# A change to a kernel

A Trainium2 kernel in Tile. Each change is traced through the code before it is run; then its result is given, and at the end why.

## The inputs

From the reference program:

~~~python
D_MODEL = 1024
BATCH = 1
SEQ = 256
DEPTH = 1
MIX_DIM = D_MODEL
HEAD_DIM = 64
ATTN_DIM = MIX_DIM // 2
N_ATTN_HEADS = ATTN_DIM // HEAD_DIM
POOL_DIM = MIX_DIM - ATTN_DIM
POOL_WINDOWS = (2, 4, 8, 16)
N_POOL_GROUPS = len(POOL_WINDOWS)
POOL_GROUP_DIM = POOL_DIM // N_POOL_GROUPS
Q_BLOCK = 128
IN_DIM = POOL_DIM + 3 * ATTN_DIM + N_ATTN_HEADS
N_EXPERT_GROUPS = 4
EXPERTS_PER_GROUP = 8
TOP_K = 2
D_EXPERT = D_MODEL // 2
PLE_DIM = 256
EPS = 1e-6
kernel_name = "hybrid_pool_fox_hmoe_ple"
_drawn_inputs = setup_inputs
def setup_inputs(seed: int = 0) -> dict:
    key = jax.random.key(seed)
    ks = jax.random.split(key, 24)
    L, D, H = DEPTH, D_MODEL, N_ATTN_HEADS
    G, E, F = N_EXPERT_GROUPS, EXPERTS_PER_GROUP, D_EXPERT
    nrm = lambda k, shape, fan_in: jax.random.normal(k, shape, jnp.float32) * (fan_in ** -0.5)
    gain = lambda k, shape: 1.0 + 0.02 * jax.random.normal(k, shape, jnp.float32)
    return {
        "x": jax.random.normal(ks[0], (BATCH, SEQ, D), jnp.float32),
        "p": jax.random.normal(ks[1], (L, BATCH, SEQ, PLE_DIM), jnp.float32),
        "g_mix": gain(ks[2], (L, D)),
        "w_in": nrm(ks[3], (L, D, IN_DIM), D),
        "b_f": jnp.linspace(1.0, 4.0, H, dtype=jnp.float32)[None, :] + 0.1 * jax.random.normal(ks[4], (L, H), jnp.float32),
        "w_pool": nrm(ks[5], (L, N_POOL_GROUPS, POOL_GROUP_DIM, POOL_GROUP_DIM), POOL_GROUP_DIM),
        "s_pool": gain(ks[6], (L, POOL_DIM)),
        "w_out": nrm(ks[7], (L, MIX_DIM, D), MIX_DIM),
        "g_ffn": gain(ks[8], (L, D)),
        "w_grp": nrm(ks[9], (L, D, G), D),
        "b_grp": 0.01 * jax.random.normal(ks[10], (L, G), jnp.float32),
        "w_rt": nrm(ks[11], (L, D, G * E), D),
        "b_rt": 0.01 * jax.random.normal(ks[12], (L, G * E), jnp.float32),
        "w_e_gate": nrm(ks[13], (L, G, E, D, F), D),
        "w_e_up": nrm(ks[14], (L, G, E, D, F), D),
        "w_e_down": nrm(ks[15], (L, G, E, F, D), F),
        "g_ple": gain(ks[16], (L, D)),
        "w_ple_gate": nrm(ks[17], (L, D, D), D),
        "w_ple_proj": nrm(ks[18], (L, PLE_DIM, D), PLE_DIM),
        "g_final": gain(ks[19], (D,)),
    }
def setup_inputs(seed=0):
    import zlib
    import numpy as np
    out = dict(_drawn_inputs(seed))
    spreads = {}
    factors = {'s_pool': 2.706,
     'b_grp': 8.0,
     'b_rt': 17.559,
     'g_ple': 64.0,
     'g_final': 8.009,
     'g_ffn': 3.869}
    for name, (base, spread) in spreads.items():
        noise = np.random.default_rng([zlib.crc32(name.encode()), seed]).standard_normal(out[name].shape)
        drawn = base * np.exp(spread * noise) if base else spread * noise
        out[name] = __import__('jax').numpy.asarray(drawn.astype(out[name].dtype))
    for name, factor in factors.items():
        out[name] = (out[name] * factor).astype(out[name].dtype)
    return out
~~~

## The kernel

This version passes the check below. Parts that the changes do not touch are left out, as marked.

~~~python
from contextlib import ExitStack
import concourse.bass as bass
import concourse.tile as tile
from concourse import mybir
from concourse.masks import make_identity
from concourse._compat import with_exitstack
F32 = mybir.dt.float32
F32R = mybir.dt.float32r
BF = mybir.dt.bfloat16
I32 = mybir.dt.int32
U32 = mybir.dt.uint32
AF = mybir.ActivationFunctionType
# ... lines 13 to 20 left out
def layer_kernel(ctx, tc, x, p, g_mix, w_in, b_f, w_pool, s_pool, w_out, g_ffn, w_grp, b_grp,
# ... lines 22 to 27 left out
    const = ctx.enter_context(tc.tile_pool(name="const", bufs=1))
    big = ctx.enter_context(tc.tile_pool(name="big", bufs=1))
    wk = ctx.enter_context(tc.tile_pool(name="wk", bufs=1))
    st = ctx.enter_context(tc.tile_pool(name="st", bufs=1))
    psA = ctx.enter_context(tc.tile_pool(name="psA", bufs=2, space=PSUM))
    psB = ctx.enter_context(tc.tile_pool(name="psB", bufs=4, space=PSUM))
    def acc(name):
        return psA.tile([128, 512], F32, tag="acc", name=name)
    def tb_(name):
# ... lines 37 to 40 left out
        return big.tile([128, 2048], dt, tag=f"R{i}", name=name)
    def halves(ids, name, rows):
        ts = [big.tile([128, 1024], F32, tag=f"R{i}", name=f"{name}{z}")
              .rearrange("p (k c) -> p k c", k=rows // 2) for z, i in enumerate(ids)]
        return ts, lambda r: ts[r // (rows // 2)][:, r % (rows // 2), :]
    def quarter(i, name, dt=F32):
        return big.tile([128, 1024], dt, tag=f"Q{i}", name=name)
# ... lines 48 to 57 left out
    w_v = [t for kh in range(2) for t in halves((f"{8 + kh}a", f"{8 + kh}b"), f"w_v{kh}", 4)[0]]
    def load_v(k2):
        nc.sync.dma_start(w_v[k2], win_v[:, 2 * k2:2 * k2 + 2, 1536:2048])
# ... lines 61 to 64 left out
    for k2 in range(4):
        load_v(k2)
    wf = quarter(3, "wf")[:, 0:64].rearrange("p (k c) -> p k c", k=8)
    nc.sync.dma_start(wf, win_v[:, :, 2048:2056])
    sprow = quarter(1, "sprow")[0:4, 0:128]
    nc.sync.dma_start(sprow, s_pool[0].rearrange("(g p) -> g p", p=128))
    w_u = by_cols(10, "w_u", 0)
    rows = const.tile([1, 44], F32, name="rows")
    nc.sync.dma_start(rows[:, 0:8], b_f)
    nc.sync.dma_start(rows[:, 8:12], b_grp)
    nc.sync.dma_start(rows[:, 12:44], b_rt)
# ... lines 76 to 80 left out
    gf = const.tile([128, 8], F32, name="gf")
    nc.sync.dma_start(gf, g_ffn[0].rearrange("(p k) -> p k", k=8))
# ... lines 83 to 128 left out
    def sumsq(dst, src, name):
        junk = wk.tile([128, src.shape[1]], BF, tag="b", bufs=2, name=name)
        return nc.scalar.activation(junk, src, AF.Square, scale=D ** -0.5, accum_out=dst)
# ... lines 132 to 143 left out
    for k2 in range(4):
        pieces.append((f"v{k2}", w_v[k2]))
# ... lines 146 to 183 left out
    slot1 = const.tile([128, 32], F32, name="slot1")
    nc.gpsimd.iota(slot1, pattern=[[1, 32]], base=1, channel_multiplier=0,
# ... lines 186 to 209 left out
    def x_transposes(tb, kh):
        pt = (tb_ if kh else acc)(f"at{tb}{kh}")
        for k4 in range(4):
            nc.tensor.transpose(pt[:, k4 * 128:(k4 + 1) * 128], X[:, tb, 4 * kh + k4::8], ident)
        return pt.rearrange("p (k t) -> p k t", k=4), wk.tile([128, 4, 128], F32, tag="a", bufs=3, name=f"a32{tb}{kh}")
    def x_gain(ats, tb, kh):
        pt, a32 = ats[tb, kh]
        nc.vector.tensor_tensor(a32, pt, gm[:, 4 * kh:4 * kh + 4, None].to_broadcast([128, 4, 128]), op=ALU.mult)
    def x_split(ats, tb, kh, eng=nc.vector):
        r = (slice(None), slice(4 * kh, 4 * kh + 4), slice(tb * 128, (tb + 1) * 128))
        nc.scalar.copy(aTh[r], ats[tb, kh][1])
        eng.tensor_tensor(aTl[r], ats[tb, kh][1], aTh[r].bitcast(F32), op=ALU.subtract)
# ... lines 222 to 225 left out
    def v_step(k2, tb):
        wh, wl = ready[f"v{k2}"]
        ts = slice(tb * 128, (tb + 1) * 128)
        for kk in range(2):
            k = 2 * k2 + kk
            mm3(ps_v[tb], (aTh[:, k, ts], aTl[:, k, ts]), (wh[:, kk, :], wl[:, kk, :]), k == 0, k == 7)
    spin = tb_("spin")
    for i in range(8):
        nc.tensor.matmul(spin[:, 0:128], lhsT=ones, rhs=ones, start=True, stop=True)
    ats = {(tb, kh): x_transposes(tb, kh) for kh in range(2) for tb in range(2)}
# ... lines 236 to 256 left out
    wfs = quarter(2, "wfs", F32R)[:, 0:128].rearrange("p (k z c) -> p k z c", z=2, k=8)
# ... lines 258 to 267 left out
    for tb in range(2):
        nc.scalar.activation(V[:, tb, :], ps_v[tb], AF.Copy, scale=r1[:, tb:tb + 1])
    psf = tb_("ps_f")
# ... lines 271 to 274 left out
    psb = tb_("ps_b")
    nc.tensor.matmul(psb[:, :44], lhsT=ones[0:1, :], rhs=rows, start=True, stop=True)
    split_upto(6)
    dg = wk.tile([128, 2, 128], F32, tag="k", bufs=3, name="dg")
    for tb in range(2):
        nc.vector.tensor_scalar(dg[:, tb, :], ident, r1[:, tb:tb + 1], None, op0=ALU.mult)
    fT = wk.tile([16, T], F32, tag="k", bufs=3, name="fT")
# ... lines 282 to 295 left out
    cTh = [quarter(z, f"cTh{z}", F32R).rearrange("p (m t) -> p m t", m=4) for z in range(2)]
    cTl = [quarter(2, "cTl0", F32R).rearrange("p (m t) -> p m t", m=4)]
# ... lines 298 to 308 left out
    def pool_map(g):
        ps = bankB(f"ps_y{g}")
        nc.tensor.matmul(ps[:, :T], lhsT=wpl[:, g, :], rhs=U[:, g, :], start=True, stop=True)
        nc.scalar.activation(cTh[0][:, g, :], ps[:, :T], AF.Copy, scale=sp[:, g:g + 1])
# ... lines 313 to 315 left out
    pss = tb_("ps_s")
    nc.tensor.transpose(pss[:, 0:4], sprow, ident[0:4, 0:4])
    psr = tb_("ps_r")
    for tb in range(2):
        nc.tensor.matmul(psr[:, tb * 128:(tb + 1) * 128], lhsT=ones, rhs=dg[:, tb, :], start=True, stop=True)
    rB = wk.tile([128, T], F32, tag="k", bufs=3, name="rB")
# ... lines 322 to 327 left out
    LF = wk.tile([128, 2, 4, 32], F32, tag="k", bufs=3, name="LF")
    nc.gpsimd.memset(LF, 0.0)
    warm = st.tile([1, 1], F32, name="warm")
    psz = tb_("ps_z")
# ... lines 332 to 352 left out
    fe_b = fe[:, :, None, :].to_broadcast([128, 2, 4, 8])
    fm_b = fm[:, :, None, :].to_broadcast([128, 2, 4, 8])
# ... lines 355 to 359 left out
    psc = tb_("ps_c")
# ... lines 361 to 364 left out
    chi = wk.tile([128, T], F32R, tag="k", bufs=3, name="chi")
# ... lines 366 to 369 left out
    def bias_rows(name, tag, hi, lo, one):
        c = wk.tile([128, T], F32R, tag=tag, name=name)
# ... lines 372 to 382 left out
    def scores(hp):
        S = [acc(f"S{2 * hp + s}") for s in range(2)]
# ... lines 385 to 403 left out
        for s in range(2):
            Pm = wk.tile([128, 384], F32, tag="a", bufs=3, name=f"P{2 * hp + s}")
# ... lines 406 to 419 left out
    def p_transposes(hp, Ps):
        pts = []
        for s in range(2):
            pt = tb_(f"pt{2 * hp + s}")
            for b in range(3):
                nc.tensor.transpose(pt[:, b * 128:(b + 1) * 128], Ps[s][:, b * 128:(b + 1) * 128], ident)
            PT = wk.tile([128, 384], F32, tag="b", bufs=2, name=f"PT{2 * hp + s}")
# ... lines 427 to 429 left out
    def values(hp, pts):
        if hp == 0:
            cTl.append(big.tile([128, 1024], F32R, tag="R5b", name="cTl1").rearrange("p (m t) -> p m t", m=4))
        po = tb_(f"pv{hp}")
# ... lines 434 to 473 left out
    for h in range(2):
        nc.gpsimd.tensor_tensor(wr[:, h], wr[:, h], gfn[:, h, :, None].to_broadcast([128, 4, 36]), op=ALU.mult)
# ... lines 476 to 490 left out
    oq0 = wk.tile([128, 2, 128], F32, tag="c0", name="oq0")
    orr0 = wk.tile([128, 2, 128], F32, tag="c1", name="or0")
# ... lines 493 to 501 left out
    def half_transposes(tb, dh):
        pt = tb_(f"tt{tb}{dh}")
        for k in range(4):
            nc.tensor.transpose(pt[:, k * 128:(k + 1) * 128], chunk(tb, dh, k), ident)
        if dh == 0:
            tTs[tb] = quarter(0, f"tT{tb}").rearrange("p (h k t) -> p h k t", h=2, k=4)
        nc.scalar.copy(tTs[tb][:, dh], pt.rearrange("p (k t) -> p k t", k=4))
    def half_logits(tb, dh, ks=range(4)):
        if tb not in psls:
            psls[tb] = acc(f"ps_l{tb}")
# ... lines 512 to 516 left out
    def choose_group(tb):
# ... lines 518 to 521 left out
        nc.vector.scalar_tensor_tensor(goh[:, tb, :], L[:, tb, 0:4], gmx[:, t1], grev,
                                       op0=ALU.is_equal, op1=ALU.mult)
        nc.vector.tensor_reduce(gfi[:, t1], goh[:, tb, :], axis=AX.X, op=ALU.max)
        nc.vector.scalar_tensor_tensor(ML[:, tb, :].rearrange("p (g e) -> p g e", g=4),
                                       goh[:, tb, :, None].to_broadcast([128, 4, 8]), gfi[:, t1],
                                       L[:, tb, 4:36].rearrange("p (g e) -> p g e", g=4),
                                       op0=ALU.subtract, op1=ALU.add)
    def choose_experts(tb):
        nc.vector.max(tv[:, tb, :], ML[:, tb, :])
        nc.vector.max_index(ti[:, tb, :], tv[:, tb, :], ML[:, tb, :])
        nc.vector.tensor_tensor(oh[:, tb], ti[:, tb, 0:2, None].to_broadcast([128, 2, 32]),
                                iou[:, None, :].to_broadcast([128, 2, 32]), op=ALU.is_equal)
    def count(tb):
        pcs = pcss[tb] = acc(f"ps_cs{tb}")
# ... lines 536 to 540 left out
    def first_slots(tb):
# ... lines 542 to 546 left out
        nc.vector.tensor_tensor(e4(oq0[:, tb, :]), pcss[tb][:, 0:4, None].to_broadcast([128, 4, 32]),
                                slot1[:, None, :].to_broadcast([128, 4, 32]), op=ALU.is_equal)
        yield
        nc.vector.tensor_tensor(e4(orr0[:, tb, :]), e4(oq0[:, tb, :]),
                                selr[:, :, None].to_broadcast([128, 4, 32]), op=ALU.mult)
# ... lines 552 to 554 left out
    def first_gather(tb, ks):
        for k in ks:
            if k not in g0:
                g0[k] = tb_(f"g0{k}") if k in (4, 5) else bankB(f"g0{k}")
            nc.tensor.matmul(g0[k][:, 0:128], lhsT=X[:, tb, k::8], rhs=orr0[:, tb, :],
                             start=tb == 0, stop=tb == 1)
    def first_gain(ks):
        for k in ks:
            if k % 2:
                nc.scalar.activation(xgs[0][:, k, :], g0[k][:, 0:128], AF.Copy, scale=gf[:, k:k + 1])
            else:
                nc.vector.tensor_scalar(xgs[0][:, k, :], g0[k][:, 0:128], gf[:, k:k + 1], None, op0=ALU.mult)
# ... lines 567 to 608 left out
    xgs, sws = {}, {}
    xgs[0] = quarter(0, "xg0").rearrange("p (k s) -> p k s", k=8)
# ... lines 611 to 626 left out
    def combine_weights():
# ... lines 628 to 635 left out
        nc.vector.tensor_tensor(comb, oh[:, :, 0, :], w1[:, :, None].to_broadcast([128, 2, 32]), op=ALU.mult)
        comb2 = st.tile([128, 2, 32], F32, tag="ML", name="comb2")
        nc.vector.tensor_tensor(comb2, oh[:, :, 1, :], w2[:, :, None].to_broadcast([128, 2, 32]), op=ALU.mult)
# ... lines 639 to 641 left out
    def token_places():
        for tb in range(2):
            nc.vector.tensor_scalar(gsel[:, tb, :], goh[:, tb, :], gfi[:, tb:tb + 1], None, op0=ALU.is_equal)
        pct = tb_("ps_ct")
# ... lines 646 to 663 left out
        nc.vector.tensor_scalar(aux[:, :, :, 0], tok[:, :, None].to_broadcast([128, 2, 4]), fit, None, op0=ALU.mult)
        nc.vector.tensor_scalar(aux[:, :, :, 1], ones[:, 0:8].rearrange("p (b g) -> p b g", b=2), fit, None,
                                op0=ALU.mult)
        nc.vector.tensor_copy(aux[:, :, :, 2], r2[:, :, None].to_broadcast([128, 2, 4]))
# ... lines 668 to 674 left out
    def stream(name, src):
        i = queue.pop(0)
        rows = src.shape[1]
        if isinstance(i, tuple):
            ts, row = halves(i, name, rows)
            for z, t in enumerate(ts):
                nc.sync.dma_start(t, src[:, z * rows // 2:(z + 1) * rows // 2, :])
            return i, row
        w = region(i, name).rearrange("p (k c) -> p k c", k=rows)
# ... lines 684 to 690 left out
    def load_first(z):
        t = quarter(3 - z, f"w_first{z}").rearrange("p (k f) -> p k f", k=2)
        nc.sync.dma_start(t, wg_v[0, :, 2 * z:2 * z + 2, :])
        first[z] = t
    def load_last():
        gu, dn, used = {}, {}, []
        for j in range(2):
            e = NE - 2 + j
            for kh in range(2):
                for nm, v in (("g", wg_v), ("u", wu_v)):
                    i, gu[nm, j, kh] = stream(f"w{nm}{e}{kh}", v[e, :, 4 * kh:4 * kh + 4, :])
# ... lines 702 to 707 left out
                    dn[j, h] = lambda c, w=w: w[:, c // 2, c % 2, :]
                else:
                    dn[j, h] = stream(f"wd{e}{h}", wd_v[e, :, h])[1]
        queue.extend(used)
        return gu, dn
    def load_pair(pi):
        if pi == NE // 2 - 1:
            return load_last()
        es = (2 * pi, 2 * pi + 1)
        gu, dn, used = {}, {}, []
        for kh in range(2):
            for nm, v in (("g", wg_v), ("u", wu_v)):
                for j, e in enumerate(es):
                    if (nm, e, kh) == ("g", 0, 0):
                        load_first(0)
                        gu[nm, j, kh] = lambda r: first[r // 2][:, r % 2, :]
                        continue
                    i, gu[nm, j, kh] = stream(f"w{nm}{e}{kh}", v[e, :, 4 * kh:4 * kh + 4, :])
                    used.append(i)
                    if (nm, e, kh) == ("u", 3, 0):
                        load_first(1)
        for ch in range(2):
            for j, e in enumerate(es):
                if (e, ch) == (3, 0):
                    extra = quarter(1, "wd_extra")
                    nc.sync.dma_start(extra, wd_v[e, :, 0, 0, :])
                    i = queue.pop(0)
                    rest = big.tile([128, 1024], F32, tag=f"R{i[0]}", name="wd_rest")
                    nc.sync.dma_start(rest, wd_v[e, :, 0, 1, :])
                    dn[j, ch] = lambda r: rest if r else extra
                else:
                    i, dn[j, ch] = stream(f"wd{e}{ch}", wd_v[e, :, ch])
                used.append(i)
        if pi == 0:
            used[0:2] = [("8a", "9a"), ("8b", "9b")]
        queue.extend(used)
        return gu, dn
    Xc, auxc, rowi, smalls, ocs = {}, {}, {}, {}, {}
    def small(g):
        if g not in smalls:
            smalls[g] = st.tile([128, 9], F32, name=f"small{g}")
        return smalls[g]
    def in_group(g):
        pg_ = wk.tile([128, 2, 128], F32, tag="c0", name=f"ing{g}")
        for tb in range(2):
            nc.vector.tensor_scalar(pg_[:, tb, :], place1, place[:, tb, g:g + 1], None, op0=ALU.is_equal)
        return pg_
    def compact(g):
        pg_ = in_group(g)
        pa = tb_(f"aux{g}p")
        for tb in range(2):
            nc.tensor.matmul(pa[:, 0:19], lhsT=pg_[:, tb, :], rhs=aux[:, tb, g, :], start=tb == 0, stop=tb == 1)
        auxc[g] = st.tile([128, 19], F32, tag="auxc", bufs=2, name=f"auxc{g}")
        nc.vector.tensor_copy(auxc[g], pa[:, 0:19])
        Xc[g] = xrows[g % 2]
        for dh in range(2):
            px = tb_(f"xc{g}{dh}")
            ds = slice(dh * 512, (dh + 1) * 512)
            for tb in range(2):
                nc.tensor.matmul(px, lhsT=pg_[:, tb, :], rhs=X[:, tb, ds], start=tb == 0, stop=tb == 1)
            nc.scalar.copy(Xc[g][:, ds], px)
    def row_numbers(g):
        rowi[g] = st.tile([128, 1], I32, name=f"rowi{g}")
# ... lines 771 to 798 stand in the diff
        sws[q] = wk.tile([128, 128], F32, tag="k", bufs=3, name=f"sw{q}")
        nc.scalar.copy(sws[q], pw[:, 0:128])
    pair_w = load_pair(0)
    def gate_up(pi, kh, gu, pg):
        xg = xgs[pi // 2]
        for k in range(4 * kh, 4 * kh + 4):
            for c in range(4):
                j = c % 2
                sl = 64 * (pi % 2) + 32 * j
                nc.tensor.matmul(pg[32 * c:32 * c + 32, :], lhsT=xg[:, k, sl:sl + 32],
                                 rhs=gu["gu"[c // 2], j, kh](k % 4), start=k == 0, stop=k == 7,
                                 tile_position=(0, 32 * c))
    def hidden(pi, pg):
        act = wk.tile([128, 512], F32, tag="a", bufs=3, name=f"act{pi}")
        nc.scalar.activation(act[64:128, :], pg[0:64, :], AF.Silu)
        nc.vector.tensor_mul(act[64:128, :], act[64:128, :], pg[64:128, :])
        return act
    def hidden_transposes(pi, act):
        pa = tb_(f"pa{pi}")
        for c in range(4):
            f0 = 256 * (c // 2)
            nc.tensor.transpose(pa[:, c * 64:(c + 1) * 64], act[64:128, f0 + c % 2:f0 + 256:2],
                                ident[64:128, 64:128])
        at = wk.tile([128, 4, 64], F32, tag="b", bufs=2, name=f"at{pi}")
        nc.vector.tensor_copy(at, pa[:, :256].rearrange("p (c s) -> p c s", c=4))
        return at
    def down(pi, act, dn, between=None):
        at = hidden_transposes(pi, act)
        if between:
            between()
        pd = acc(f"pd{pi}")
        for c in range(4):
            for gI in range(4):
                j, dh = gI % 2, gI // 2
                nc.tensor.matmul(pd[32 * gI:32 * gI + 32, :], lhsT=at[:, c, 32 * j:32 * j + 32],
                                 rhs=dn[j, c // 2](c % 2)[:, dh * 512:(dh + 1) * 512],
                                 start=c == 0, stop=c == 3, tile_position=(0, 32 * gI))
        return pd
    def stack(pi, pd, ys):
        rs = slice(64 * (pi % 2), 64 * (pi % 2) + 64)
        nc.scalar.copy(ys[rs, 0:512], pd[0:64, :])
        nc.vector.tensor_copy(ys[rs, 512:1024], pd[64:128, :])
    Ys = {}
    def scatter(q, ys):
        g, last = q // 2, q == NQ - 2
        if q % 2 == 0:
            Ys[g] = [bankB(f"Y{g}{dh}") for dh in range(2)]
        for dh in range(2):
            nc.tensor.matmul(Ys[g][dh], lhsT=sws[q], rhs=ys[:, dh * 512:(dh + 1) * 512],
                             start=q % 2 == 0, stop=q % 2 == 1 or last)
    def load_embedding():
        p_in = wk.tile([128, 2, 256], F32, tag="b", bufs=2, name="p_in")
        nc.sync.dma_start(p_in, p[0, 0].rearrange("(b p) e -> p b e", p=128))
        i, wpp = stream("wpp", w_ple_proj[0].rearrange("(p k) c -> p k c", k=2))
        queue.append(i)
        return p_in, wpp
    def embedding(p_in, wpp):
        psp = tb_("ps_p")
        for k in range(2):
            for tb in range(2):
                nc.tensor.transpose(psp[:, k * 256 + tb * 128:k * 256 + (tb + 1) * 128],
                                    p_in[:, tb, k::2], ident)
        pT = wk.tile([128, 2, T], F32, tag="a", bufs=3, name="pT")
        nc.vector.tensor_copy(pT, psp.rearrange("p (k t) -> p k t", k=2))
        for i in range(4):
            ps = tb_(f"pp{i}")
            for k in range(2):
                nc.tensor.matmul(ps, lhsT=pT[:, k, (i // 2) * 128:(i // 2 + 1) * 128],
                                 rhs=wpp(k)[:, (i % 2) * 512:(i % 2 + 1) * 512], start=k == 0, stop=k == 1)
            nc.scalar.copy(PP[i // 2][:, (i % 2) * 512:(i % 2 + 1) * 512], ps)
    def load_gate():
        v = w_ple_gate[0].rearrange("(q p k) c -> q p k c", q=4, k=2)
        return [stream(f"wpg{i}", v[i])[1] for i in range(4)]
    pws = [pair_w, load_pair(1)]
    p0, p1 = queue[0:8], queue[8:20]
    queue[0:20] = p1[0:4] + p0[0:4] + p1[4:8] + p0[4:8] + p1[8:12]
    pgs0 = [acc(f"pg{pi}") for pi in range(2)]
    gate_up(0, 0, pws[0][0], pgs0[0])
    gate_up(1, 0, pws[1][0], pgs0[1])
    first_gather(1, (4, 5))
    for k in (6, 7):
        for tb in range(2):
            first_gather(tb, (k,))
    first_gain(range(4, 8))
    gate_up(0, 1, pws[0][0], pgs0[0])
    act0 = hidden(0, pgs0[0])
    combine_weights()
    token_places()
    gate_up(1, 1, pws[1][0], pgs0[1])
    pair_w = load_pair(2)
    yss = {0: quarter(3, "ys0")}
    pd = down(0, act0, pws[0][1])
    act1 = hidden(1, pgs0[1])
    stack(0, pd, yss[0])
# ... lines 893 to 907 stand in the diff
    LG = 3
    def chunk2(m):
        q, k = m // 2, m % 2
        return slice(256 * q + k, 256 * (q + 1), 2)
    def last_gain():
        nc.gpsimd.dma_start(gfB[0:1, :], g_final.rearrange("(o d) -> o d", o=1))
        pgs_ = [tb_(f"gfb{dh}") for dh in range(2)]
        for dh in range(2):
            nc.tensor.matmul(pgs_[dh], lhsT=ones[0:1, :], rhs=gfB[0:1, dh * 512:(dh + 1) * 512], start=True, stop=True)
        for dh in range(2):
            nc.scalar.activation(gfB[:, dh * 512:(dh + 1) * 512], pgs_[dh], AF.Copy, scale=RAW)
    def add_rows(g):
        for dh in range(2):
            xs = Xc[g][:, dh * 512:(dh + 1) * 512]
            nc.vector.tensor_add(xs, xs, Ys[g][dh])
    def half_norm(g):
        half_squares(g)
        half_root(g)
    def half_squares(g, dhs=range(2)):
        for dh in dhs:
            sumsq(small(g)[:, 1 + dh:2 + dh], Xc[g][:, dh * 512:(dh + 1) * 512], f"sq3{g}{dh}")
    def half_root(g):
        s = small(g)[:, 1:3]
        r3[g] = small(g)[:, 3:4]
        rsqrt(r3[g], s[:, 0:1], s[:, 1:2], f"r3s{g}", True)
    def fin_tile(g):
        if g < LG:
            return two_halves(r_ht, f"fin{g}")
        t = big.tile([128, 2048], F32, tag="X", name=f"fin{g}")
        return [t[:, 0:1024], t[:, 1024:2048]]
    fins = {}
    def turn(g, mh):
        hT = fins[g][0].rearrange("p (m t) -> p m t", m=8)
        pt = tb_(f"ht{g}{mh}")
        for m4 in range(4):
            nc.tensor.transpose(pt[:, m4 * 128:(m4 + 1) * 128], Xc[g][:, chunk2(4 * mh + m4)], ident)
        nc.vector.tensor_tensor(hT[:, 4 * mh:4 * mh + 4, :], pt.rearrange("p (m t) -> p m t", m=4),
                                gpm[:, 4 * mh:4 * mh + 4, None].to_broadcast([128, 4, 128]), op=ALU.mult)
        hTs[g] = hT
    def z_direct(g, ms):
        if g not in Z:
            Z[g] = [bankB(f"Z{g}{i}") for i in range(2)]
        for m in ms:
            for i in range(2):
                nc.tensor.matmul(Z[g][i], lhsT=hTs[g][:, m, :], rhs=wpg[m // 2](m % 2)[:, 512 * i:512 * i + 512],
                                 start=m == 0, stop=m == 7)
    def z_keep():
        for i in range(2):
            nc.scalar.copy(fins[LG][0][:, 512 * i:512 * i + 512], Z[LG][i])
    def z_again():
        Z[LG] = [bankB(f"Ze{i}") for i in range(4)]
        for i in range(4):
            nc.tensor.matmul(Z[LG][i][:, 0:256], lhsT=ident, rhs=fins[LG][0][:, 256 * i:256 * i + 256], start=True,
                             stop=False)
    def embedding_rows(g, dh):
        if dh == 0:
            ings[g] = in_group(g)
            PPc[g] = fins[g][1]
        ds = slice(dh * 512, (dh + 1) * 512)
        pp = tb_(f"ppc{g}{dh}")
        for tb in range(2):
            nc.tensor.matmul(pp, lhsT=ings[g][:, tb, :], rhs=PP[tb][:, ds], start=tb == 0, stop=tb == 1)
        nc.scalar.activation(PPc[g][:, ds], pp, AF.Copy, scale=0.5)
    def gates(g):
        c = 1024 // len(Z[g])
        for i, z in enumerate(Z[g]):
            nc.scalar.activation(fins[g][0][:, c * i:c * i + c], z[:, 0:c], AF.Tanh, scale=r3[g])
    def finish(g, o):
        sg, n = fins[g][0], len(Z[g])
        us = [slice(1024 // n * i, 1024 // n * (i + 1)) for i in range(n)]
        hs = [slice(dh * 512, (dh + 1) * 512) for dh in range(2)]
        s4, r4 = small(g)[:, 4:8], small(g)[:, 8:9]
        for i, u in enumerate(us):
# ... lines 981 to 990 stand in the diff
        nc.gpsimd.indirect_dma_start(out[0], bass.IndirectOffsetOnAxis(ap=rowi[g].bitcast(U32), axis=0), o, None,
                                     bounds_check=T - 1, oob_is_err=False)
    def dense_path():
        tD = [t.rearrange("p (k t) -> p k t", k=4) for t in two_halves(r_ht, "tD")]
        for tb in range(2):
            for kh in range(2):
                pt = tb_(f"td{tb}{kh}")
                for k4 in range(4):
                    nc.tensor.transpose(pt[:, k4 * 128:(k4 + 1) * 128], X[:, tb, 4 * kh + k4::8], ident)
                nc.vector.tensor_copy(tD[kh][:, :, tb * 128:(tb + 1) * 128],
                                      pt.rearrange("p (k t) -> p k t", k=4))
        dgd = wk.tile([128, 2, 128], F32, tag="c0", name="dgd")
        prd = tb_("prd")
        for tb in range(2):
            nc.vector.tensor_scalar(dgd[:, tb, :], ident, r2[:, tb:tb + 1], None, op0=ALU.mult)
            nc.tensor.matmul(prd[:, tb * 128:(tb + 1) * 128], lhsT=ones, rhs=dgd[:, tb, :], start=True, stop=True)
        rbd = wk.tile([128, T], F32, tag="c1", name="rbd")
        nc.vector.tensor_copy(rbd, prd[:, :T])
        for k in range(8):
            t = tD[k // 4][:, k % 4, :]
            nc.vector.scalar_tensor_tensor(t, t, gf[:, k:k + 1], rbd,
                                           op0=ALU.mult, op1=ALU.mult)
        wdd_v = w_e_down[0].rearrange("g e (c p) d -> (g e) p c d", p=128)
        wgu_v = [v[0].rearrange("g e (p k) f -> (g e) p k f", k=8) for v in (w_e_gate, w_e_up)]
        with tc.For_i(0, NE, 1) as e:
            aD = [wk.tile([128, 2, T], F32, tag="b", bufs=2, name=f"aD{z}") for z in range(2)]
# ... lines 1017 to 1023 stand in the diff
                        nc.tensor.matmul(ph[j][:, :T], lhsT=wgu[:, k, :], rhs=tD[k // 4][:, k % 4, :],
                                         start=k == 0, stop=k == 7)
                a = aD[c // 2][:, c % 2, :]
                nc.scalar.activation(a, ph[0][:, :T], AF.Silu)
                nc.vector.tensor_mul(a, a, ph[1][:, :T])
            cc = st.tile([128, 2], F32, tag="cc", name="cc")
            nc.vector.tensor_copy(cc, comb[:, :, bass.ds(e, 1)].rearrange("p b o -> p (b o)"))
            for dh in range(2):
                pdd = [tb_(f"pdd{dh}{tb}") for tb in range(2)]
                for c in range(4):
                    wdc = wk.tile([128, 512], F32, tag="a", bufs=3, name=f"wdc{dh}{c}")
                    nc.gpsimd.dma_start(wdc, wdd_v[bass.ds(e, 1), :, c, dh * 512:(dh + 1) * 512]
                                      .rearrange("o p d -> p (o d)"))
                    for tb in range(2):
                        nc.tensor.matmul(pdd[tb], lhsT=aD[c // 2][:, c % 2, tb * 128:(tb + 1) * 128], rhs=wdc,
                                         start=c == 0, stop=c == 3)
                for tb in range(2):
                    xs = X[:, tb, dh * 512:(dh + 1) * 512]
                    nc.vector.scalar_tensor_tensor(xs, pdd[tb], cc[:, tb:tb + 1], xs, op0=ALU.mult, op1=ALU.add)
        hD = [t.rearrange("p (m t) -> p m t", m=4) for t in two_halves(r_ht, "hD")]
        for tb in range(2):
            for mh in range(2):
                pt = tb_(f"hd{tb}{mh}")
                for m4 in range(4):
                    nc.tensor.transpose(pt[:, m4 * 128:(m4 + 1) * 128], X[:, tb, chunk2(4 * mh + m4)], ident)
                nc.vector.tensor_tensor(hD[mh][:, :, tb * 128:(tb + 1) * 128],
                                        pt.rearrange("p (m t) -> p m t", m=4),
                                        gpm[:, 4 * mh:4 * mh + 4, None].to_broadcast([128, 4, 128]), op=ALU.mult)
        sD = st.tile([128, 2, 4], F32, name="sD")
        for tb in range(2):
            for dh in range(2):
                sumsq(sD[:, tb, dh:dh + 1], X[:, tb, dh * 512:(dh + 1) * 512], f"sqd{tb}{dh}")
            rD = st.tile([128, 2], F32, name=f"rD{tb}")
            rsqrt(rD[:, 0:1], sD[:, tb, 0:1], sD[:, tb, 1:2], f"rd3{tb}", True)
            for dh in range(2):
                ds = slice(dh * 512, (dh + 1) * 512)
                xs = X[:, tb, ds]
                zD = acc(f"zd{tb}{dh}")
                for m in range(8):
                    nc.tensor.matmul(zD, lhsT=hD[m // 4][:, m % 4, tb * 128:(tb + 1) * 128], rhs=wpg[m // 2](m % 2)[:, ds],
                                     start=m == 0, stop=m == 7)
                sg = wk.tile([128, 512], F32, tag="a", bufs=3, name=f"sgd{tb}{dh}")
                nc.scalar.activation(sg, zD, AF.Tanh, scale=rD[:, 0:1])
                nc.vector.scalar_tensor_tensor(sg, sg, 1.0, PP[tb][:, ds], op0=ALU.add, op1=ALU.mult)
                nc.vector.scalar_tensor_tensor(xs, sg, 0.5, xs, op0=ALU.mult, op1=ALU.add)
                sumsq(sD[:, tb, 2 + dh:3 + dh], xs, f"sqe{tb}{dh}")
            rsqrt(rD[:, 1:2], sD[:, tb, 2:3], sD[:, tb, 3:4], f"rd4{tb}", True)
            for dh in range(2):
                ds = slice(dh * 512, (dh + 1) * 512)
# ... lines 1073 to 1081 stand in the diff
        return slice(64 * (pi % 2), 64 * (pi % 2) + 64)
    def gained(pi):
        yTs[pi] = wk.tile([128, 8, 64], F32, tag="a", bufs=3, name=f"yT{pi}")
        pt = tb_(f"yt{pi}")
        rs = half_of(pi)
        for m in range(8):
            nc.tensor.transpose(pt[:, m * 64:(m + 1) * 64], yss[pi // 2][rs, chunk2(m)], ident[rs, rs])
        nc.vector.tensor_tensor(yTs[pi], pt.rearrange("p (m s) -> p m s", m=8),
                                gpm[:, :, None].to_broadcast([128, 8, 64]), op=ALU.mult)
    def z_rows(pi, ms=range(8)):
        if ms[0] == 0:
            zls[pi] = acc(f"zl{pi}")
        for m in ms:
            for dh in range(2):
                nc.tensor.matmul(zls[pi][64 * dh:64 * dh + 64, :], lhsT=yTs[pi][:, m, :],
                                 rhs=wpg[m // 2](m % 2)[:, dh * 512:(dh + 1) * 512],
                                 start=m == 0, stop=m == 7, tile_position=(0, 64 * dh))
        if ms[-1] == 7:
            if pi == NP - 4:
                zs[pi // 2] = quarter(0, "zs6")
            stack(pi, zls[pi], zs[pi // 2])
    def z_scatter(q, gs, n=128):
        for g in gs:
            nc.tensor.matmul(Z[LG][g][:, 0:256], lhsT=sws[q][0:n, :], rhs=zs[q][0:n, 256 * g:256 * g + 256],
                             start=False, stop=False)
    zs = {}
    sw1 = last_o = oq1 = None
    def last_slots():
        nonlocal oq1
        oq1 = wk.tile([128, 128], F32, tag="c0", name="oq1")
        nc.vector.tensor_tensor(oq1.rearrange("p (g s) -> p g s", g=4),
                                auxc[LG][:, 18:19, None].to_broadcast([128, 4, 32]),
                                slot1[:, None, :].to_broadcast([128, 4, 32]), op=ALU.is_equal)
        nc.vector.tensor_scalar(oq1, oq1, auxc[LG][:, 10:11], None, op0=ALU.mult)
    def last_weights():
        nonlocal sw1
        ps = tb_("sw1p")
        nc.tensor.transpose(ps[:, 0:128], oq1, ident)
        sw1 = wk.tile([128, 128], F32, tag="c1", name="sw1")
        nc.scalar.copy(sw1, ps[:, 0:128])
    def last_rows_home():
        nonlocal last_o
        zs[NQ - 1], last_o = two_halves(r_ht, "last")
    def new_fin(g):
        fins[g] = fin_tile(g)
    def scatter_q(q):
        scatter(q, yss[q])
    todo = {pi: [[], [], [], []] for pi in range(2, NP - 1)}
    def plan(pi, *places):
        for have, new in zip(todo[pi], places):
# ... lines 1132 to 1154 stand in the diff
                 [lambda e=e: half_norm(e)])
            end = [lambda e=e: gates(e), lambda e=e: finish(e, fins[e][1])]
        if g == 1:
            plan(at + 1, zs_of(e, 0, 1, 2), zs_of(e, 3), zs_of(e, 4), zs_of(e, 5, 6, 7))
            plan(at + 2, [], emb_of(e)[:1], emb_of(e)[1:], end)
        elif g == 2:
            plan(at, [], [], [], zs_of(e, 0, 1, 2))
            plan(at + 1, zs_of(e, 3, 4), zs_of(e, 5), zs_of(e, 6), zs_of(e, 7) + emb_of(e) + end)
        elif g == 3:
            plan(at, [], [], [], zs_of(e, 0, 1, 2, 3))
            plan(at + 1, zs_of(e, 4, 5), zs_of(e, 6), zs_of(e, 7), end[:1])
            plan(at + 2, end[1:])
    plan(2, [], [], [], [lambda: embedding(*emb)])
    plan(4, [], [], [], [last_gain])
    plan(10, [lambda: compact(LG), lambda: new_fin(LG), lambda: row_numbers(LG)],
         [lambda: turn(LG, 0), lambda: turn(LG, 1)], zs_of(LG, 0), zs_of(LG, 1, 2, 3) + [lambda: new_fin(LG - 1)] +
         emb_of(LG - 1))
    plan(11, zs_of(LG, 4, 5), [], [], zs_of(LG, 6, 7) + [z_keep] + emb_of(LG))
    plan(12, [], [], [], [lambda: gained(12)])
    plan(13, zr(12, 0, 1), zr(12, 2), [], zr(12, 3, 4, 5, 6, 7) + [last_slots, lambda: scatter_q(NQ - 2), last_weights,
                                                                    lambda: gained(13), lambda: add_rows(LG)])
    plan(14, [z_again] + zr(13, 0, 1, 2), zr(13, 3, 4), zr(13, 5),
         zr(13, 6, 7) + [lambda: gained(14), last_rows_home, lambda: z_scatter(NQ - 2, range(4))])
    rv = nc.values_load(ovi[0:1, 0:1], min_val=0, max_val=1)
    def fill(pi, n):
        for f in todo[pi][n]:
            f()
    for pi in range(2, NP - 1):
        gu, dn = pair_w
        if pi == 2:
            PP = two_halves(split_region(), "PP")
            emb = load_embedding()
        if pi == 4:
            wpg = load_gate()
            r_ht = split_region()
            gfB = quarter(3, "gfB")
        if pi == 8:
            todo[pi][0].pop(0)()
            in_order.close()
            with tc.If(rv > 0):
                dense_path()
            in_order.enter_context(tc.manual_schedule(engines=ordered))
        pair_w = load_pair(pi + 1)
        pg = acc(f"pg{pi}")
        gate_up(pi, 0, gu, pg)
        fill(pi, 0)
        if pi % 2 == 0:
            yss[pi // 2] = quarter(1, f"ys{pi // 2}")
        gate_up(pi, 1, gu, pg)
        act = hidden(pi, pg)
        fill(pi, 1)
        pd = down(pi, act, dn, lambda: fill(pi, 2))
        stack(pi, pd, yss[pi // 2])
        fill(pi, 3)
    pi, Q = NP - 1, NQ - 1
    gu, dn = pair_w
    ys, Zl = yss[Q], Z[LG]
    pgs, acts, ats1, zl1 = {}, {}, {}, {}
    wide = last_o[:, 0:512].rearrange("p (j d c) -> p j d c", j=2, d=2)
    zw = quarter(0, "zw")[:, 0:256]
    def rows_of(j):
        return slice(half_of(pi).start + 32 * j, half_of(pi).start + 32 * j + 32)
    def gate_up1(j, kh):
        if kh == 0:
            pgs[j] = acc(f"pg{pi}{j}")
        for k in range(4 * kh, 4 * kh + 4):
            for c in range(4):
                nc.tensor.matmul(pgs[j][32 * c:32 * c + 32, 0:256], lhsT=xgs[Q][:, k, rows_of(j)],
                                 rhs=gu["gu"[c // 2], j, kh](k % 4)[:, 256 * (c % 2):256 * (c % 2) + 256],
                                 start=k == 0, stop=k == 7, tile_position=(0, 32 * c))
    def hidden1(j):
        a = acts[j] = wk.tile([128, 256], F32, tag="a", bufs=3, name=f"act{pi}{j}")
        nc.scalar.activation(a[64:128, :], pgs[j][0:64, 0:256], AF.Silu)
        nc.vector.tensor_mul(a[64:128, :], a[64:128, :], pgs[j][64:128, 0:256])
    def hidden_transposes1(j):
        pa = tb_(f"pa{pi}{j}")
# ... lines 1231 to 1233 left out
        ats1[j] = wk.tile([128, 2, 64], F32, tag="b", bufs=2, name=f"at{pi}{j}")
        nc.vector.tensor_copy(ats1[j], pa[:, 0:128].rearrange("p (c s) -> p c s", c=2))
    def down1(j, dh, rhs):
        pd = (tb_ if dh else acc)(f"pd{pi}{j}{dh}")
# ... lines 1238 to 1250 left out
    def y_last(dh):
        ds = slice(dh * 512, (dh + 1) * 512)
        pys = tb_(f"yl{dh}")
        nc.tensor.matmul(pys, lhsT=sws[Q], rhs=ys[:, ds], start=True, stop=True)
        nc.vector.tensor_add(Xc[LG][:, ds], Xc[LG][:, ds], pys)
    def gained1(j, dh):
        if pi not in yTs:
            yTs[pi] = wk.tile([128, 8, 64], F32, tag="a", bufs=3, name=f"yT{pi}")
        pt = tb_(f"yt{pi}{j}{dh}")
        nc.tensor.transpose(pt[:, 0:128], wide[:, j, dh, :], ident)
        nc.vector.tensor_tensor(yTs[pi][:, 4 * dh:4 * dh + 4, 32 * j:32 * j + 32],
                                pt[:, 0:128].rearrange("p (m s) -> p m s", m=4),
                                gpm[:, 4 * dh:4 * dh + 4, None].to_broadcast([128, 4, 32]), op=ALU.mult)
    def z_rows1(j, ms):
        if ms[0] == 0:
            zl1[j] = acc(f"zl{pi}{j}")
# ... lines 1267 to 1304 left out
    half_squares(LG, (0,))
    z_rows1(1, (2, 3))
    y_last(1)
    half_squares(LG, (1,))
    z_rows1(1, range(4, 8))
    half_root(LG)
# ... lines 1311 to 1315 left out
    gates(LG)
    finish(LG, last_o)
# ... lines 1318 to 1340 left out
~~~

## The check

Each version is built for the chip and then run in the instruction-level simulator with its race detector on. The run must end, and the outputs must be finite and agree with the reference within bounds. A version can fail by a data race, a semaphore race, a deadlock, NaN or inf, wrong values, a read of memory that it has not written, or a refusal by the build. The simulator fills memory that was never written with NaN and refuses most reads of bytes that still belong to an earlier tile. Tile gives a tile its slot at its first write; tiles of one tag take their slots in the order in which the code first writes them, while other ready work may be reordered; a deadlock over slots is found when the kernel is built.

## Change 1, to the kernel above

~~~diff
--- before.py
+++ after.py
@@ -771,28 +771,37 @@
         free = small(g)[:, 0:1]
         nc.vector.tensor_scalar(free, auxc[g][:, 1:2], -1.0, 1.0, op0=ALU.mult, op1=ALU.add)
         nc.vector.scalar_tensor_tensor(rowi[g], free, past, auxc[g][:, 0:1], op0=ALU.mult, op1=ALU.add)
-    def one_hots(q):
-        a, e = auxc[q // 2], 11 + 4 * (q % 2)
-        oo = wk.tile([128, 2, 128], F32, tag="c1", name=f"oq{q}")
-        nc.vector.tensor_tensor(oo[:, 0, :].rearrange("p (e s) -> p e s", e=4),
-                                a[:, e:e + 4, None].to_broadcast([128, 4, 32]),
-                                slot1[:, None, :].to_broadcast([128, 4, 32]), op=ALU.is_equal)
-        nc.vector.tensor_scalar(oo[:, 1, :], oo[:, 0, :], a[:, 2:3], None, op0=ALU.mult)
-        return oo[:, 0, :], oo[:, 1, :]
-    def gather(q, kh, orr, bank=tb_):
-        if q not in xgs:
-            xgs[q] = quarter((0, 2)[q % 2], f"xg{q}").rearrange("p (k s) -> p k s", k=8)
-        pg = bank(f"pgx{q}{kh}")
-        for k4 in range(4):
-            nc.tensor.matmul(pg[:, k4 * 128:(k4 + 1) * 128], lhsT=Xc[q // 2][:, 4 * kh + k4::8], rhs=orr,
-                             start=True, stop=True)
-        nc.vector.tensor_tensor(xgs[q][:, 4 * kh:4 * kh + 4, :], pg.rearrange("p (k t) -> p k t", k=4),
-                                gf[:, 4 * kh:4 * kh + 4, None].to_broadcast([128, 4, 128]), op=ALU.mult)
-    def spread_weights(q, oq):
-        oc = ocs[q] = wk.tile([128, 128], F32, tag="c2", name=f"oc{q}")
-        e = 3 + 4 * (q % 2)
-        nc.vector.tensor_tensor(oc.rearrange("p (e s) -> p e s", e=4), oq.rearrange("p (e s) -> p e s", e=4),
-                                auxc[q // 2][:, e:e + 4, None].to_broadcast([128, 4, 32]), op=ALU.mult)
+    def one_hots(g):
+        a = auxc[g]
+        oo = wk.tile([128, 2, 128], F32, tag="c1", name=f"oq{g}")
+        oc = wk.tile([128, 2, 128], F32, tag="c2", name=f"oc{g}")
+        for z in range(2):
+            q = 2 * g + z
+            at4 = lambda c: a[:, c + 4 * z:c + 4 * z + 4, None].to_broadcast([128, 4, 32])
+            o4 = oo[:, z, :].rearrange("p (e s) -> p e s", e=4)
+            nc.vector.tensor_tensor(o4, at4(11), slot1[:, None, :].to_broadcast([128, 4, 32]), op=ALU.is_equal)
+            ocs[q] = oc[:, z, :]
+            nc.vector.tensor_tensor(ocs[q].rearrange("p (e s) -> p e s", e=4), o4, at4(3), op=ALU.mult)
+        nc.vector.tensor_scalar(oo, oo, a[:, 2:3], None, op0=ALU.mult)
+        return oo
+    def gather(g, k2, oo, bank=tb_):
+        for z in range(2):
+            if 2 * g + z not in xgs:
+                xgs[2 * g + z] = quarter((0, 2)[z], f"xg{2 * g + z}").rearrange("p (k s) -> p k s", k=8)
+        pg = bank(f"pgx{g}{k2}")
+        for k in range(2):
+            nc.tensor.matmul(pg[:, k * 256:(k + 1) * 256], lhsT=Xc[g][:, 2 * k2 + k::8],
+                             rhs=oo.rearrange("p z s -> p (z s)"), start=True, stop=True)
+        pk = pg.rearrange("p (k t) -> p k t", k=2)
+        for z in range(2):
+            if (g, z) == (0, 0):
+                continue
+            o, i = xgs[2 * g + z][:, 2 * k2:2 * k2 + 2, :], pk[:, :, 128 * z:128 * z + 128]
+            if z:
+                nc.vector.tensor_tensor(o, i, gf[:, 2 * k2:2 * k2 + 2, None].to_broadcast([128, 2, 128]), op=ALU.mult)
+            else:
+                for k in range(2):
+                    nc.scalar.activation(o[:, k, :], i[:, k, :], AF.Copy, scale=gf[:, 2 * k2 + k:2 * k2 + k + 1])
     def scatter_weights(q):
         pw = tb_(f"sw{q}p")
         nc.tensor.transpose(pw[:, 0:128], ocs[q], ident)
@@ -893,15 +902,12 @@
     pd = down(1, act1, pws[1][1])
     xrows = two_halves(split_region(), "xrows")
     compact(0)
-    oq, orr = one_hots(0)
-    spread_weights(0, oq)
+    oo = one_hots(0)
     scatter_weights(0)
-    oq, orr = one_hots(1)
-    spread_weights(1, oq)
+    scatter_weights(1)
     stack(1, pd, yss[0])
-    for kh in range(2):
-        gather(1, kh, orr)
-    scatter_weights(1)
+    for k2 in range(4):
+        gather(0, k2, oo)
     gpm = gp.rearrange("p q k -> p (q k)")
     nc.gpsimd.tensor_scalar(gpm, gpm, 0.5 * RAW, None, op0=ALU.mult)
     hTs, PPc, Z, r3, ings = {}, {}, {}, {}, {}
@@ -981,10 +987,10 @@
             nc.vector.scalar_tensor_tensor(sg[:, u], sg[:, u], 1.0, PPc[g][:, u], op0=ALU.add, op1=ALU.mult)
             nc.vector.tensor_add(Xc[g][:, u], Xc[g][:, u], sg[:, u])
             sumsq(s4[:, i:i + 1], Xc[g][:, u], f"sq4{g}{i}")
+            if n == 4 and i == 3:
+                for j in (1, 2):
+                    nc.vector.tensor_add(s4[:, 0:1], s4[:, 0:1], s4[:, j:j + 1])
         nc.vector.tensor_tensor(o[:, hs[0]], Xc[g][:, hs[0]], gfB[:, hs[0]], op=ALU.mult)
-        if n == 4:
-            nc.vector.tensor_add(s4[:, 0:1], s4[:, 0:1], s4[:, 1:2])
-            nc.vector.tensor_add(s4[:, 0:1], s4[:, 0:1], s4[:, 2:3])
         rsqrt(r4, s4[:, 0:1], s4[:, n - 1:n], f"r4s{g}", True)
         nc.scalar.activation(o[:, hs[0]], o[:, hs[0]], AF.Copy, scale=r4)
         nc.vector.scalar_tensor_tensor(o[:, hs[1]], Xc[g][:, hs[1]], r4, gfB[:, hs[1]], op0=ALU.mult, op1=ALU.mult)
@@ -1017,7 +1023,7 @@
             for c in range(4):
                 ph = [acc(f"ph{c}{j}") for j in range(2)]
                 for j in range(2):
-                    wgu = quarter(1 + j, f"wgu{c}{j}").rearrange("p (k f) -> p k f", k=8)
+                    wgu = quarter(1, f"wgu{c}{j}").rearrange("p (k f) -> p k f", k=8)
                     nc.gpsimd.dma_start(wgu, wgu_v[j][bass.ds(e, 1), :, :, c * 128:(c + 1) * 128]
                                       .rearrange("o p k f -> p (o k) f"))
                     for k in range(8):
@@ -1073,9 +1079,8 @@
                 nc.vector.scalar_tensor_tensor(X[:, tb, ds], X[:, tb, ds], rD[:, 1:2], gfB[:, ds], op0=ALU.mult,
                                                op1=ALU.mult)
         nc.gpsimd.dma_start(out[0].rearrange("(b p) d -> p b d", p=128), X)
-    def new_quad(q):
-        oqs[q] = one_hots(q)
-        spread_weights(q, oqs[q][0])
+    def new_slots(g):
+        oqs[g] = one_hots(g)
     oqs = {}
     yTs, zls, ysl, zsl = {}, {}, {}, {}
     def half_of(pi):
@@ -1132,23 +1137,21 @@
             have.extend(new)
     def zs_of(g, *ms):
         return [lambda m=m: z_direct(g, (m,)) for m in ms]
-    def quad_rows(q):
-        return ([lambda: scatter_weights(q), lambda: gather(q, 0, oqs[q][1])],
-                [lambda: gather(q, 1, oqs[q][1], acc)])
+    def group_rows(g):
+        return ([lambda: scatter_weights(2 * g), lambda: gather(g, 0, oqs[g])],
+                [lambda: gather(g, 1, oqs[g], acc), lambda: gather(g, 2, oqs[g]),
+                 lambda: scatter_weights(2 * g + 1), lambda: gather(g, 3, oqs[g])])
     def zr(pi, *ms):
         return [lambda: z_rows(pi, ms)]
     def emb_of(g):
         return [lambda dh=dh: embedding_rows(g, dh) for dh in range(2)]
     for g in range(LG + 1):
-        rows = quad_rows(2 * g + 1)
         if g:
-            plan(4 * g, [lambda g=g: scatter_q(2 * g - 1), lambda g=g: new_quad(2 * g + 1), lambda g=g: add_rows(g - 1)],
-                 *rows)
+            plan(4 * g, [lambda g=g: scatter_q(2 * g - 1), lambda g=g: add_rows(g - 1)])
         if g < LG:
             plan(4 * g + 2, [lambda g=g: scatter_q(2 * g), lambda g=g: row_numbers(g)])
-            plan(4 * g + 3, [lambda: compact(1), lambda: new_quad(2)] if g == 0 else
-                 [lambda g=g: compact(g + 1), lambda g=g: new_quad(2 * g + 2)] if g == 1 else [lambda: new_quad(6)],
-                 *quad_rows(2 * g + 2))
+            plan(4 * g + 3, [lambda g=g: compact(g + 1), lambda g=g: new_slots(g + 1)] if g < LG - 1 else
+                 [lambda: new_slots(LG)], *group_rows(g + 1))
         e, at = g - 1, 4 * g
         if g:
             plan(at, [], [], [lambda e=e: e < LG - 1 and new_fin(e), lambda e=e: turn(e, 0), lambda e=e: turn(e, 1)],
~~~

### Trace

1. Hunks in order.
   - `one_hots(g)` now builds both quads of a group. It makes `oo` [128,2,128] in tag "c1" and `oc` [128,2,128] in tag "c2", which was [128,128].
   - `gather(g, k2, oo)` runs two 256-wide matmuls per bank. It writes `xgs[2g]` (Q0) by ScalarE and `xgs[2g+1]` (Q2) by VectorE.
   - The prologue calls `one_hots(0)`, both `scatter_weights`, then four gathers.
   - `finish` moves the two adds on `s4`.
   - `dense_path` puts both `wgu` tiles in Q1.
   - `new_slots` replaces `new_quad`, and `group_rows` replaces `quad_rows`. The slots and gathers of group g+1 are now all at pi = 4g+3, and none are at 4g.

2. `one_hots` values. With z=0, `at4(11)` gives columns 11:15 and `at4(3)` gives 3:7. With z=1 they give 15:19 and 7:11. The old `e = 11 + 4*(q%2)` and `3 + 4*(q%2)` give the same columns, and `auxc` is 19 wide. `ocs[q]` must use the unscaled one-hot. It is written inside the loop, and `tensor_scalar(oo, oo, a[:, 2:3], ...)` follows the loop. That in-place write has identical input and output patterns, so no element is read after another element's write. Each half of `oo` and `oc` is written before it is read.

3. `gather` shapes. For k2=3, k=1, `lhsT=Xc[g][:, 7::8]` is 128 columns, and the output is `pg[:, 256:512]`. Two outputs of 256 fp32 fill one 2 KiB bank exactly. Does the second `start=True` spoil the first? The Trainium skill's PSUM page says the flag clears bits, not data, over the bank, and neither product accumulates further. The view `pk[:, :, 128z:128z+128]` is [128,2,128]. It matches `xgs[...][:, 2k2:2k2+2, :]` and gf columns 2k2 and 2k2+1. For k2=0..3 all eight k are covered.

4. ScalarE (z=0) and VectorE (z=1) read one bank of `pg`. Could they collide? They touch one PSUM tile, and Tile orders any two engines on a bank of one tensor, so the reads are serialised. Every byte of `pg` was written by the matmuls. The ScalarE form, `AF.Copy` with a [128,1] `gf` scale, computes the same product as the multiply.

5. Group 0. `xgs[0]` exists already from `quarter(0, "xg0")`, so only `xgs[1]` is made, in Q2. `(g, z) == (0, 0)` skips rewriting `xgs[0]`. Q2 last held `w_first1`, read by `gate_up(0, 0)` earlier in the code. Pair 2 reads xg1 after the four gathers. This closes.

6. Q2 for later groups. At pi=3, `gate_up(3, 0)` and `gate_up(3, 1)` read xg1 in Q2. `group_rows(1)` lands in places 1 and 2, and `fill(pi, 1)` stands after `gate_up(pi, 1)` and `hidden`. So xg3's first write follows all reads of xg1 in code order, and the slot wait can be met. At pi=7, xg5 replaces xg3 the same way; at pi=11, xg7 replaces xg5, which pairs 10 and 11 read. Q0: xg2 replaces xg0, last read at pi=1. xg6 serves pairs 12 and 13, and `zs6` takes Q0 in place 3 of pi=13.

7. Does anything else take Q2 in the newly longer lives? Between 3 and 4, and between 11 and 12, the printed tiles are `gfB` in Q3, `ys` in Q1 and `fin` tiles in other regions. Between 7 and 8 stands `dense_path`, whose `wgu` for j=1 used Q2 and would wait on a live xg5. The diff moves it to Q1.

8. Is Q1 free there? ys3 is in Q1, and its last reader is `scatter_q(3)`. For pi=8, place 0 starts with `scatter_q(3)` from g=2, and `todo[pi][0].pop(0)()` runs it before `dense_path`. ys4 is taken after. Inside, wgu for j=1 waits for the eight matmuls of j=0, which are ahead on TensorE and do not depend on the j=1 load. Each DMA and its matmuls alternate over one slot, with no cycle.

9. Dense and the small tags. `rbd` takes c1: `oo` of group 2 is last read by `gather(2, 3, ...)` at pi=7, so it is released. `dgd` uses c0, which the diff does not touch. c2 holds both `ocs` until `scatter_weights(5)` at pi=7, and the next `oc` is at pi=11.

10. Tag "k", bufs=3, is the tight one. At pi=3, sws[1] is live until `scatter_q(1)` at pi=4, and sws[2] and sws[3] are added. sws[0] was last read by `scatter_q(0)` at pi=2. That is three live tiles in three slots. At pi=7: sws[3] is live, sws[4] and sws[5] come in, and sws[2] died at pi=6. At pi=11: sws[5] is live (read at 12), sws[6] and sws[7] come in, and sws[4] died at pi=10. In rotation order sws[3] follows sws[0], sws[5] follows sws[2], and sws[7] follows sws[4]; each predecessor is already dead. Later q=6 and q=7 stay, and no printed new "k" tile follows. It fits exactly.

11. Data lives. `new_slots(3)` and `group_rows(3)` at pi=11 need `auxc[3]` and `Xc[3]`, which `compact(LG)` writes at pi=10. For g=0 and g=1, `compact(g + 1)` precedes `new_slots(g + 1)` in the list. The odd quad used to read Xc[g] at 4g and now reads it at 4g-1. `add_rows(g)` changes it only at 4g+4 (pi=13 for LG), so the gathers see the original rows. Lambdas in `group_rows` bind the function's own g and look up `oqs[g]` when called.

12. PSUM tags. Place 2 takes one `acc` for k2=1 before `pd`. `pg{pi}` was consumed by `hidden`, and each gathered bank is drained by the next copies. The other banks come from `tb_`, whose definition is left out, and each is emptied before the next one in code order. No tile is held over.

13. `finish`. For n=4, the adds run at i=3 after columns 0, 1 and 2 were produced, giving s4[0]+s4[1]+s4[2]. `rsqrt` still adds column 3 via `s4[:, n - 1:n]`. The sum is the same, only earlier in issue.

14. Space. c2 grows by at most 512 bytes per partition. The region and pool lines that would form a total are left out.

15. Forecast. The riskiest accesses are the third live `sws` in tag "k" and xg5 in Q2 across `dense_path`. The first is closed by `scatter_q(2g)` at 4g+2 releasing its slot. The second is closed by `wgu = quarter(1, ...)` together with the popped `scatter_q(3)`. No printed line leads to a failure; some doubt stays with the left-out space and tag users.

Verdict before the run: it passes the check (chance of passing: 87 in 100).

### Result

The version passed the check.

## Why change 1 passed

A near version deadlocked:

~~~text
DeadlockException: Deadlock detected!
Tile wgu01_2497 (needed by I-2428, BassTileConditionalBlock from kernel.py::1197) is waiting for a slot of tag 'Q2' of pool 'big' (bufs=1); all of that tag's slots are held by xg5_2370.
Tile wg190_2761 (needed by I-2762, InstDMACopy from kernel.py::684) is waiting for a slot of tag 'R7' of pool 'big' (bufs=1); all of that tag's slots are held by wg160_2282.
Tile wu180_2763 (needed by I-2764, InstDMACopy from kernel.py::684) is waiting for a slot of tag 'R10' of pool 'big' (bufs=1); all of that tag's slots are held by wg170_2284.
[cut]
~~~

From that version to this one:

~~~diff
--- before.py
+++ after.py
@@ -1024,5 +1024,5 @@
                 ph = [acc(f"ph{c}{j}") for j in range(2)]
                 for j in range(2):
-                    wgu = quarter(1 + j, f"wgu{c}{j}").rearrange("p (k f) -> p k f", k=8)
+                    wgu = quarter(1, f"wgu{c}{j}").rearrange("p (k f) -> p k f", k=8)
                     nc.gpsimd.dma_start(wgu, wgu_v[j][bass.ds(e, 1), :, :, c * 128:(c + 1) * 128]
                                       .rearrange("o p k f -> p (o k) f"))
~~~

The change writes xg5 earlier. Before it, the odd quad of group 2 was gathered at pair 8, after `dense_path`, so Q2 was free there because xg3 had been read for the last time at pair 7. Now `group_rows(2)` writes xg5 into Q2 at pair 7. Its last readers are the `gate_up` calls of pairs 10 and 11, behind the conditional block. Tag Q2 has bufs=1.

The near version kept `wgu = quarter(1 + j, ...)`. For j=1 this asks for Q2 inside that block. Its message says so: wgu01, needed by the BassTileConditionalBlock, waits for Q2 "held by xg5". Tile schedules the `If` as one unit, so it cannot start, and the readers that would release xg5 stand after it. The R7 and R10 waits of wg190 and wu180 are likely consequences of the same stall.

`quarter(1, ...)` puts both weight tiles in Q1. Q1 is free because `todo[pi][0].pop(0)()` runs `scatter_q(3)`, the last reader of ys3, before the block, and ys4 is taken after it. Inside, the j=1 load waits only for the eight matmuls of j=0. The deciding rule, one slot for a tag with bufs=1, held until the tile's last access, comes from the code and the message.

On a chip. No chip run of this version is shown, and a pass in the simulator leaves that open.

The trace in hindsight. The forecast was right. Step 7 decided it: it named `wgu` for j=1 waiting on a live xg5, which is the wait the near version's message prints. Step 8 closed the move to Q1 with `scatter_q(3)`. The recounts hold: xg5 is written at pair 7 and read at pairs 10 and 11; tag "k" has three live `sws` at pairs 3, 7 and 11, each following a dead predecessor; c2 grows by at most 512 bytes per partition. Steps 12 and 14 rested in part on left-out lines, the body of `tb_` and the space total. The pass settles both for the build and this simulator run.

To carry over. When a change writes a tile of a bufs=1 tag earlier, so that it lives across a Tile `If` block, check every tile first written inside that block for the same tag, computed tags such as `quarter(1 + j, ...)` included. Check also that the tag it moves to has had its last read before the block.
